# A change to a kernel

A Trainium2 kernel in raw Bass. Each change is traced through the code before it is run; then its result is given, and at the end why.

## The inputs

From the reference program:

~~~python
D_MODEL = 1024
BATCH = 1
SEQ = 256
DEPTH = 2
N_HEADS = 16
HEAD_DIM = D_MODEL // N_HEADS
N_A_LAYERS = DEPTH // 2
N_B_LAYERS = DEPTH - N_A_LAYERS
Q_BLOCK = 128
DILATED_GROUPS = ((128, 1), (512, 4), (2048, 16))
N_GROUPS = len(DILATED_GROUPS)
NUM_BUCKETS = 32
MAX_DISTANCE = 2048
D_FF = -(-8 * D_MODEL // (3 * 256)) * 256
RMS_EPS = 1e-6
NEG_INF = -1e30
kernel_name = "yoco_stickbreak_dilated_hybrid"
_drawn_inputs = setup_inputs
def setup_inputs(seed: int = 0) -> dict:
    key = jax.random.key(seed)
    ks = jax.random.split(key, 12)
    f32 = jnp.float32
    d = D_MODEL
    x = jax.random.normal(ks[0], (BATCH, SEQ, d), f32)
    norm_gains = 1.0 + 0.1 * jax.random.normal(ks[1], (DEPTH, 4, d), f32)
    w_qkv_a = jax.random.normal(ks[2], (N_A_LAYERS, d, 3 * d), f32) * d ** -0.5
    w_o_a = jax.random.normal(ks[3], (N_A_LAYERS, d, d), f32) * d ** -0.5
    g_kv = 1.0 + 0.1 * jax.random.normal(ks[4], (d,), f32)
    w_kv_b = jax.random.normal(ks[5], (d, N_GROUPS * 2 * d), f32) * d ** -0.5
    w_q_b = jax.random.normal(ks[6], (N_B_LAYERS, d, N_GROUPS * d), f32) * d ** -0.5
    w_o_b = jax.random.normal(ks[7], (N_B_LAYERS, d, d), f32) * d ** -0.5
    rel_bias = 0.5 * jax.random.normal(ks[8], (NUM_BUCKETS, N_HEADS), f32)
    w_gate_up = jax.random.normal(ks[9], (DEPTH, d, 2 * D_FF), f32) * d ** -0.5
    w_down = jax.random.normal(ks[10], (DEPTH, D_FF, d), f32) * D_FF ** -0.5
    return {"x": x, "norm_gains": norm_gains, "w_qkv_a": w_qkv_a, "w_o_a": w_o_a,
            "g_kv": g_kv, "w_kv_b": w_kv_b, "w_q_b": w_q_b, "w_o_b": w_o_b,
            "rel_bias": rel_bias, "w_gate_up": w_gate_up, "w_down": w_down}
def setup_inputs(seed=0):
    import zlib
    import numpy as np
    out = dict(_drawn_inputs(seed))
    spreads = {}
    factors = {}
    for name, (base, spread) in spreads.items():
        noise = np.random.default_rng([zlib.crc32(name.encode()), seed]).standard_normal(out[name].shape)
        drawn = base * np.exp(spread * noise) if base else spread * noise
        out[name] = __import__('jax').numpy.asarray(drawn.astype(out[name].dtype))
    for name, factor in factors.items():
        out[name] = (out[name] * factor).astype(out[name].dtype)
    return out
~~~

## The kernel

This version passes the check below. Parts that the changes do not touch are left out, as marked.

~~~python
import math
import numpy as np
import concourse.bass as bass
from concourse import mybir
from contextlib import ExitStack
D = 1024
SEQ = 256
P = 128
NT = SEQ // P
KT = D // P
NH = 16
DH = D // NH
# ... lines 13 to 18 left out
R = GROUPS[1][1]
# ... lines 20 to 22 left out
EPS = 1e-6
SCALE = DH ** -0.5
OUTSIDE = -1e30
LOWEST = -3e38
HALF = D // 2
UNIT = 2048
RAW = 3
# ... lines 30 to 36 stand in the diff
WOB0 = B0 + 6 * PAIRS
FB0 = WOB0 + 4
UNITS = FB0 + 3 * STEPS
def shape_constants():
    i = np.arange(P)
    eye = np.eye(P, dtype=np.float32)
    later = (i[:, None] > i[None, :]).astype(np.float32)
# ... lines 44 to 63 left out
def build(nc, x, norm_gains, w_qkv_a, w_o_a, g_kv, w_kv_b, w_q_b, w_o_b, rel_bias, w_gate_up, w_down,
# ... lines 65 to 69 left out
    qkv_dram = w_qkv_a[0].rearrange("(k p) (c n) -> p c k n", p=P, c=3)
# ... lines 71 to 77 left out
    with ExitStack() as ctx:
        def sb(name, shape, dt=F32):
            return ctx.enter_context(nc.sbuf_tensor(name, shape, dt))
        def sem(name):
            return ctx.enter_context(nc.semaphore(name))
        bands = [bass.AP(bias_rows.tensor, bias_rows.offset + 2 * RUN * r,
                         [[(2 * R - 1) * 2 * RUN, NH], [1, RUN], [2 * RUN, R], [1, RUN]]) for r in range(R)]
        raw = sb("raw", [P, RAW, UNIT])
        w_hi = sb("w_hi", [P, CUT, UNIT], F32R)
        w_lo = sb("w_lo", [P, CUT, UNIT], F32R)
        xt = sb("xt", [P, 2, KT, SEQ], F32R)
# ... lines 89 to 93 left out
        gains = sb("gains", [P, 9 * KT])
# ... lines 95 to 101 left out
        def carve(n, at=None):
            end[0] = (end[0] if at is None else at) + n
            assert end[0] <= WORK
            return work[:, end[0] - n:end[0]]
        gain_in = carve(P, 0)
        select_in = carve(R * 2 * RUN)
        rel_in = carve(NH)
        mask_in = carve(NG * 2 * P)
        bias_out = carve(R * 2 * RUN)
        WA = 3 * P
        qa = carve(SEQ)
        ka = carve(SEQ)
        va = carve(NT * 2 * P).rearrange("p (t n) -> p t n", t=NT)
        later = carve(P)
        strict = carve(P)
        at = end[0]
        ell, spl, arg, wts = (carve(2 * WA).rearrange("p (h n) -> p h n", h=2) for _ in range(4))
        in_xkv = [xkv[:, n, :, :].rearrange("p k s -> p (k s)") for n in range(2)]
# ... lines 120 to 125 stand in the diff
        silu = carve(NT * FC).rearrange("p (t n) -> p t n", t=NT)
        hid = carve(NT * FC).rearrange("p (t n) -> p t n", t=NT)
        qb = carve(NG * SEQ, 0).rearrange("p (g n) -> p g n", g=NG)
        kb = carve(NG * SEQ).rearrange("p (g n) -> p g n", g=NG)
        vb = [carve(NT * NG * P).rearrange("p (t n) -> p t n", t=NT) for _ in range(2)]
        prob = [carve(NT * WB) for _ in range(2)]
        turned = prob
        both_bias = carve(SEQ + WB + 2 * WB)
        bias = [both_bias[:, (SEQ + WB) * b:(SEQ + WB) * b + 2 * WB] for b in range(2)]
        band = carve(NT * SEQ).rearrange("p (t s) -> p t s", t=NT)
        own_band = carve(RUN).rearrange("p (o n) -> p o n", o=1)
        whole = carve(SEQ)
        low = ob[:, :, :].rearrange("p t n -> p (t n)")
        def column(first):
            return lambda n, t: stat[:, first + NT * n + t:first + NT * n + t + 1]
        x_sq, x_rs, h_sq0, h_sq1, h_rs = (column(8 * c) for c in range(5))
        h_sq = (h_sq0, h_sq1)
        peak, npeak, total, inv = (stat[:, 40 + 4 * c:44 + 4 * c] for c in range(4))
        ps = ctx.enter_context(nc.psum_tensor("ps", [P, 8 * 512], F32))
        def bank(b, lo=0, n=512):
            return ps[:, 512 * b + lo:512 * b + lo + n]
        def two_heads(b, n):
            return bank(b, 0, 2 * n).rearrange("p (h n) -> p h n", h=2)
        def banks(b, m, n):
# ... lines 150 to 156 stand in the diff
        eye_in, ones_in, later_in, strict_in, gain_in_s, bias_in, mask_in_s = (sem(n) for n in (
            "eye_in", "ones_in", "later_in", "strict_in", "gain_in", "bias_in", "mask_in"))
        post_in, band_in, bias_stored, out_stored = (sem(n) for n in (
            "post_in", "band_in", "bias_stored", "out_stored"))
        zeros_made = sem("zeros_made")
        gain_done, gain_made, bias_done, bias_out_made, mask_made, expo_made = (sem(n) for n in (
            "gain_done", "gain_made", "bias_done", "bias_out_made", "mask_made", "expo_made"))
        x_made, delta_made, xsq_made, hsq_made, xrs_made, hrs_made, mean_made = (sem(n) for n in (
            "x_made", "delta_made", "xsq_made", "hsq_made", "xrs_made", "hrs_made", "mean_made"))
        xt_done, xt_hi, xt_made, diag_made, rows_done, rows_made = (sem(n) for n in (
            "xt_done", "xt_hi", "xt_made", "diag_made", "rows_done", "rows_made"))
        acc_done = sem("acc_done")
        ot_hi, ot_made = sem("ot_hi"), sem("ot_made")
        z_done, r_done, pva_done = (sem(n) for n in ("z_done", "r_done", "pva_done"))
        qka_made, va_made, abs_made, exp_made, ell_made = (sem(n) for n in (
            "qka_made", "va_made", "abs_made", "exp_made", "ell_made"))
        spl_made, spl_masked, spl_hi, spl_cut_made, arg_made, stay_made, wts_made, wts_masked = (sem(n) for n in (
            "spl_made", "spl_masked", "spl_hi", "spl_cut_made", "arg_made", "stay_made", "wts_made", "wts_masked"))
        exact_made = sem("exact_made")
        job_done, qkb_made, vb_made, q1_done = (sem(n) for n in ("job_done", "qkb_made", "vb_made", "q1_done"))
        block_done, low_made, low_used = (sem(n) for n in ("block_done", "low_made", "low_used"))
        bias_made, s_done, sum_made, peak_made, prob_made, inv_made, norm_made, pt_done, pt_made, pvb_done = (
            sem(n) for n in ("bias_made", "s_done", "sum_made", "peak_made", "prob_made", "inv_made", "norm_made",
                             "pt_done", "pt_made", "pvb_done"))
        up0_done, silu_made, hid_made, ht_done, ht_hi, ht_made = (sem(n) for n in (
            "up0_done", "silu_made", "hid_made", "ht_done", "ht_hi", "ht_made"))
        block = ctx.enter_context(nc.Block())
        def query_a(p):
            return A0 + (3 * p + 1 if p else 0)
        def value_a(h):
            return A0 + (3 * h if h else 2)
        def size(s):
            return KT * P if s < WOA0 else 4 * NG * P if B0 <= s < WOB0 else UNIT
        def parts(s):
            if B0 <= s < WOB0:
                return NG
            first = FA0 if s < B0 else FB0
            n = s - first
# ... lines 195 to 198 left out
        def store(queue, t, half, r):
            cols = slice(HALF * half, HALF * half + HALF)
            queue.dma_start(by_residue(out[0])[2 * t + r][:, cols], xn[RUN * r:RUN * r + RUN, t, cols]
                            ).then_inc(out_stored, 16)
        BLOCK_BANK = (0, 1, 2, 3, 2, 3)
        def hidden_at(i):
            return slice(2, 4) if i == STEPS - 1 else slice(0, 2)
# ... lines 206 to 209 left out
        def x_turned(n, t, k):
            if n == 2:
                return 8 + 4 * t + k // 2 + 1
            return (4 if n == 1 else 16) + 2 * t + k // 4 + 1
        @block.sync
        def _(sp):
            def load(s, j, shape, src):
# ... lines 217 to 222 stand in the diff
                                 ).then_inc(landed[s % RAW], 16)
            def query_key_a(p, j, cs=range(2)):
                for c in cs:
                    load(query_a(p) + c, j, lambda r: r.rearrange("p (k n) -> p k n", k=KT),
                         qkv_dram[:, c, :, ds(j * (2 * P) + p * P, P)])
            def half_values_a(h, j):
                k4, cols = slice(4 * (h % 2), 4 * (h % 2) + 4), ds(j * (2 * P) + h // 2 * (2 * P), 2 * P)
                load(value_a(h), j, lambda r: r.rearrange("p (k n) -> p k n", k=4), qkv_dram[:, 2, k4, cols])
            def step_a(p, j):
                query_key_a(p, j)
                half_values_a(p + 1, j)
            def pair_b(p, j):
                for n, c in enumerate((2, 1, 0) if p == 0 else (0, 1, 2)):
                    for half in range(2):
                        k4, cols = slice(4 * half, 4 * half + 4), ds(j * P + p * P, P)
                        load(B0 + 6 * p + 2 * n + half, j,
                             lambda r: r.rearrange("p (k g n) -> p k g n", k=4, g=NG),
                             q_dram[:, k4, :, cols] if c == 0 else kv_dram[:, c - 1, k4, :, cols])
# ... lines 241 to 246 left out
            def swiglu(l, s0):
                gate_up(l, s0, 0, 0)
                with sp.Fori(0, (STEPS - 1) // 2) as j:
                    for i in (1, 2):
                        gate_up(l, s0 + 3 * i - 1, i, j)
                        two_rows(s0 + 3 * i + 1, j, down_dram[l][:, ds(j * 4 + 2 * (i - 1), 2), :])
                two_rows(s0 + 3 * STEPS - 1, 0, down_dram[l][:, 2 * STEPS - 2:2 * STEPS, :])
# ... lines 254 to 263 stand in the diff
            sp.dma_start(rel_in[0:BUCKETS, :], rel_bias).then_inc(bias_in, 16)
            sp.dma_start(later, square[:, 1, :]).then_inc(later_in, 16)
# ... lines 266 to 274 stand in the diff
            sp.wait_ge(xt_done, 4)
            sp.wait_ge(xsq_made, NT)
            for r in range(R):
                sp.dma_start(xn[RUN * (r % 2):RUN * (r % 2) + RUN, r // 2, :], by_residue(x[0])[r]).then_inc(x_again, 16)
            swiglu(0, FA0)
            pair_b(0, 0)
            with sp.Fori(0, PAIRS - 1) as j:
# ... lines 282 to 285 left out
            for t in range(NT):
                for half in range(2):
                    sp.wait_ge(x_made, 6 * NT + 2 * t + half + 1)
                    store(sp, t, half, 0)
                    if t == 0:
                        store(sp, t, half, 1)
            sp.wait_ge(out_stored, 64 * NT)
        @block.gpsimd
        def _(pool):
# ... lines 295 to 319 left out
            for t in range(NT):
                inst = pool.tensor_scalar(ob[:, t, :], eye[:, :], x_rs(0, t), None, ALU.mult)
# ... lines 322 to 368 left out
        def _(act):
            def hi(s, j=0):
                act.wait_ge(landed[s % RAW], j * (16 * (parts(s) + parts(s + RAW))) + arrived(s))
                if s >= CUT:
                    act.wait_ge(w_used, j * 6 + (s - CUT + 1))
                act.activation(w_hi[:, s % CUT, 0:size(s)], raw[:, s % RAW, 0:size(s)], ACT.Copy
                               ).then_inc(hi_made, 1)
            def square_h(b, t, last, halves=range(2)):
                for half in halves:
# ... lines 378 to 381 left out
                    else:
                        act.wait_ge(*((acc_done, 2 * b + 2) if half == 0 else (w_used, last + 1)))
                        act.wait_ge(hsq_made, 2 * NT * b + 1 + half)
                    cols = slice(HALF * half, HALF * half + HALF)
                    act.activation(squares[:, cols], ps[:, D * t + HALF * half:D * t + HALF * half + HALF], ACT.Square,
                                   scale=D ** -0.5, accum_out=h_sq[half](b, t)).then_inc(hsq_made, 1)
# ... lines 388 to 392 left out
            def cut_x(n, t, first_bank, dst, gain, ks=range(KT)):
                for k in ks:
                    if k % 4 == 0:
                        act.wait_ge(xt_done, x_turned(n, t, k))
                    act.activation(dst[:, 0, k, P * t:P * t + P], bank(first_bank + k // 4, P * (k % 4), P), ACT.Copy,
                                   scale=gains[:, KT * gain + k:KT * gain + k + 1]).then_inc(xt_hi, 1)
            def cut_xkv(t, ks=range(KT)):
                for k in ks:
                    if k % 2 == 0:
                        act.wait_ge(xt_done, x_turned(2, t, k))
                    act.activation(xkv[:, 0, k, P * t:P * t + P], x_block(k, t), ACT.Copy,
                                   scale=gains[:, KT * 8 + k:KT * 8 + k + 1]).then_inc(xt_hi, 1)
            def cut_xq():
                for k in range(KT):
                    act.activation(xt[:, 0, k, :], x_block(k, 0, NT), ACT.Copy, scale=gains[:, KT * 4 + k:KT * 4 + k + 1]
                                   ).then_inc(xt_hi, NT)
# ... lines 409 to 421 left out
            def attend_a(a, j, between):
# ... lines 423 to 427 left out
                act.activation(ell, ell, ACT.Exp, scale=-1.0).then_inc(exp_made, 1)
                act.wait_ge(exp_made, j * 2 + a + 1)
                act.activation(ell, ell, ACT.Ln, bias=1.0).then_inc(ell_made, 1)
                if a % 2 == 0:
                    act.wait_ge(w_used, j * 6 + value_a(a + 1) + 1)
# ... lines 433 to 437 left out
                act.activation(spl_cut[0], spl, ACT.Copy).then_inc(spl_hi, 1)
# ... lines 439 to 442 left out
            def attend_b(a, j, hh):
                act.wait_ge(peak_made, j * 4 + 2 * a + hh + 1)
                for t in range(NT):
                    c, cols = 2 * hh + t, slice(WB * t, WB * t + WB)
                    inst = act.activation(prob[hh][:, cols], prob[hh][:, cols], ACT.Exp, bias=npeak[:, c:c + 1],
                                          accum_out=total[:, c:c + 1])
                inst.then_inc(prob_made, 1)
            def transposed_b(a, j, hh):
                act.wait_ge(pt_done, j * 4 + 2 * a + hh + 1)
                act.activation(turned[hh], ps[:, 512 * (4 + 2 * hh):512 * (4 + 2 * hh) + NT * WB], ACT.Copy
                               ).then_inc(pt_made, 1)
            def low_b(p, j, n):
                if n % 3 == 2:
                    act.wait_ge(w_used, j * 12 + B0 + 6 * p + 2 * (n // 3) + 2)
# ... lines 457 to 460 left out
                act.activation(low, bank(BLOCK_BANK[n], SEQ, SEQ), ACT.Copy).then_inc(low_made, 1)
            def value_b(p, j, t):
# ... lines 463 to 466 left out
                else:
                    act.wait_ge(w_used, j * 12 + B0 + 6 * p + 6 if p else B0 + 2)
# ... lines 469 to 471 left out
                even, odd = slice(0, RUN), slice(RUN, P)
                act.activation(v[even, 0:2], src[even, 0:2], ACT.Copy, scale=x_rs(2, t)[even])
                act.activation(v[odd, 0:3:2], src[odd, 0:3:2], ACT.Copy, scale=x_rs(2, t)[odd])
                act.activation(v[odd, 1], src[even, 2], ACT.Copy, scale=x_rs(2, t)[even])
                act.activation(v[even, 2], src[odd, 1], ACT.Copy, scale=x_rs(2, t)[odd]).then_inc(vb_made, 1)
# ... lines 477 to 501 left out
            def silu_of(l, s, i, j, t):
                if t == 0:
                    act.wait_ge(up0_done, j * 2 + l * STEPS + i + 1)
                else:
                    act.wait_ge(w_used, j * 6 + s + 2)
                if i >= 1:
                    act.wait_ge(hid_made, j * 4 + 2 * (l * STEPS + i - 1) + t + 1)
                act.activation(silu[:, t, :], bank(4 + t, 0, FC), ACT.Silu, scale=x_rs(2 * l + 1, t)
# ... lines 510 to 518 left out
            def swiglu(l, s0, last_units):
# ... lines 520 to 522 left out
                    if t == 0:
                        hi(s0 + 4)
                swiglu_step(l, s0, 1, 0, range(s0 + 5, s0 + 8))
                with act.Fori(0, (STEPS - 3) // 2) as j:
                    for i in (2, 3):
                        swiglu_step(l, s0, i, j, range(s0 + 3 * i + 2, s0 + 3 * i + 5))
                swiglu_step(l, s0, STEPS - 1, 0, last_units)
# ... lines 530 to 555 stand in the diff
                    act.wait_ge(later_in, 16)
                    act.wait_ge(ones_in, 16)
                    act.activation(later_r, later, ACT.Copy)
                    act.activation(ones_r, ones[:, :], ACT.Copy).then_inc(exact_made, 1)
            def step_a(a, j):
                s = A0 + 3 * a + 7
                attend_a(a, j, [lambda: (hi(s, j), hi(s + 1, j)), lambda: hi(s + 2, j)])
            step_a(0, 0)
            act.preload_act_table_set("natural_log_exp_and_others")
            with act.Fori(0, 2) as j:
                step_a(1, j)
                step_a(2, j)
            step_a(PAIRS - 3, 0)
# ... lines 569 to 592 left out
            with act.Fori(0, 2) as j:
# ... lines 594 to 611 left out
        def _(dve):
            def lo(s, j=0):
                dve.wait_ge(hi_made, j * 6 + s + 1)
                n, c = size(s), s % CUT
                dve.tensor_tensor(w_lo[:, c, 0:n], raw[:, s % RAW, 0:n], w_hi[:, c, 0:n].bitcast(F32), ALU.subtract
                                  ).then_inc(lo_made, 1)
            def cut_x(n, t, first_bank, dst, gain, ks=range(KT)):
                for k in ks:
                    if k % 4 == 0:
                        dve.wait_ge(xt_hi, KT * n + k + 4)
                    dve.scalar_tensor_tensor(dst[:, 1, k, P * t:P * t + P], bank(first_bank + k // 4, P * (k % 4), P),
                                             gains[:, KT * gain + k:KT * gain + k + 1],
                                             dst[:, 0, k, P * t:P * t + P].bitcast(F32), ALU.mult, ALU.subtract
                                             ).then_inc(xt_made, 1)
            def cut_xkv(t, ks=range(KT)):
                for k in ks:
                    if k % 2 == 0:
                        dve.wait_ge(xt_hi, KT * (4 + t) + k + 2)
                    dve.scalar_tensor_tensor(xkv[:, 1, k, P * t:P * t + P], x_block(k, t),
                                             gains[:, KT * 8 + k:KT * 8 + k + 1],
                                             xkv[:, 0, k, P * t:P * t + P].bitcast(F32), ALU.mult, ALU.subtract
                                             ).then_inc(xt_made, 1)
            def cut_xq():
                for k in range(KT):
                    if k % 2 == 0:
                        dve.wait_ge(xt_hi, KT * 6 + NT * (k + 2))
                    dve.scalar_tensor_tensor(xt[:, 1, k, :], x_block(k, 0, NT), gains[:, KT * 4 + k:KT * 4 + k + 1],
                                             xt[:, 0, k, :].bitcast(F32), ALU.mult, ALU.subtract
                                             ).then_inc(xt_made, NT)
            def scale_h(b, t, halves=range(2)):
                dve.wait_ge(post_in, 16 * (b + 1))
                for half in halves:
                    n, cols = 2 * (NT * b + t) + half + 1, slice(HALF * half, HALF * half + HALF)
# ... lines 645 to 647 left out
                    dve.tensor_tensor(delta[:, cols], bank(2 * t + half), post[:, cols], ALU.mult
                                      ).then_inc(delta_made, 1)
            def update(b, t, halves=range(2)):
                for half in halves:
                    n, cols = 2 * (NT * b + t) + half + 1, slice(HALF * half, HALF * half + HALF)
# ... lines 653 to 657 left out
                    dve.scalar_tensor_tensor(xn[:, t, cols], delta[:, cols], h_rs(b, t), xn[:, t, cols],
                                             ALU.mult, ALU.add).then_inc(x_made, 1)
            def boundary(b, s, gain):
# ... lines 661 to 663 left out
                cut_x(n, 0, 6, xt, gain, range(4))
                scale_h(b, 1, [0])
                cut_x(n, 0, 6, xt, gain, range(4, 8))
                scale_h(b, 1, [1])
                update(b, 1)
                cut_x(n + 1, 1, 0, xt, gain)
                lo(s)
            def make_diagonal(n):
                dve.wait_ge(xrs_made, NT * n + NT)
                for t in range(NT):
                    inst = dve.tensor_scalar(ob[:, t, :], eye[:, :], x_rs(n, t), None, ALU.mult)
# ... lines 675 to 679 left out
            def cut_ot(k, src, n):
# ... lines 681 to 683 left out
                dve.tensor_tensor(lo_, src, hi_.bitcast(F32), ALU.subtract).then_inc(ot_made, 1)
# ... lines 685 to 690 left out
            def scores_a(a, j):
# ... lines 692 to 695 left out
                dve.tensor_tensor(diagonals(spl), diagonals(spl), strict4, ALU.mult).then_inc(spl_masked, 1)
                dve.scalar_tensor_tensor(arg, z, 0.0, ell, ALU.min, ALU.subtract).then_inc(arg_made, 1)
                dve.wait_ge(spl_hi, j * 2 + a + 1)
                dve.tensor_tensor(spl_cut[1], spl, spl_cut[0].bitcast(F32), ALU.subtract).then_inc(spl_cut_made, 1)
            def stay_a(a, j):
                dve.wait_ge(arg_made, j * 2 + a + 1)
                dve.wait_ge(r_done, j * 2 + a + 1)
                for lo_, n, b in ((0, SEQ, 5), (SEQ, P, 6)):
                    part = arg[:, :, lo_:lo_ + n]
                    inst = dve.tensor_tensor(part, part, two_heads(b, n), ALU.subtract)
                inst.then_inc(stay_made, 1)
            def mask_a(a, j):
# ... lines 708 to 714 stand in the diff
                s = A0 + 3 * p + 4
                if p >= 2:
                    outputs_a(p - 2, j)
                scores_a(p - 1, j)
                take_qk_a(p, j)
                stay_a(p - 1, j)
                lo(s, j)
                mask_a(p - 1, j)
                lo(s + 1, j)
                lo(s + 2, j)
# ... lines 725 to 727 left out
            def take_first_pair():
                dve.wait_ge(job_done, 2)
                dve.tensor_tensor(kb[:, 0:2, :], two(0), rows2, ALU.mult).then_inc(qkb_made, 1)
                lo(B0 + 6)
                dve.wait_ge(job_done, 3)
                dve.tensor_tensor(kb[:, 2, :], bank(1, 0, SEQ), rows[:, :], ALU.mult)
                dve.scalar_tensor_tensor(qb[:, 0, :], bank(1, SEQ, SEQ), SCALE, rows[:, :], ALU.mult, ALU.mult
                                         ).then_inc(qkb_made, 1)
                lo(B0 + 7)
                dve.wait_ge(q1_done, 1)
                dve.scalar_tensor_tensor(qb[:, 1, :], bank(0, 0, SEQ), SCALE, rows[:, :], ALU.mult, ALU.mult)
                dve.wait_ge(w_used, B0 + 6)
                dve.scalar_tensor_tensor(qb[:, 2, :], bank(1, 0, SEQ), SCALE, rows[:, :], ALU.mult, ALU.mult
                                         ).then_inc(qkb_made, 1)
            def take_block(p, j, n):
# ... lines 743 to 747 left out
                if n < NG:
                    inst = dve.scalar_tensor_tensor(qb[:, n, :], whole, SCALE, rows[:, :], ALU.mult, ALU.mult)
                else:
                    inst = dve.tensor_tensor(kb[:, n - NG, :], whole, rows[:, :], ALU.mult)
                inst.then_inc(qkb_made, 1)
            def scored(hh, t):
                c = 2 * hh + t
                return dve.tensor_tensor_reduce(
                    out=prob[hh][:, WB * t:WB * t + WB], in0=bank(2 + 2 * hh + t, 0, WB), in1=bias[hh][:, SEQ * t:SEQ * t + WB],
                    scale=1.0, scalar=LOWEST, op0=ALU.add, op1=ALU.max, accum_out=peak[:, c:c + 1])
            def peaks(a, j):
# ... lines 759 to 768 left out
                for hh in range(2):
                    cols = slice(2 * hh, 2 * hh + 2)
                    dve.wait_ge(sum_made, h + hh + 1)
                    dve.tensor_scalar(npeak[:, cols], peak[:, cols], -1.0, None, ALU.mult).then_inc(peak_made, 1)
            def normalize(a, j, hh):
                h = j * 4 + 2 * a + hh
                cols = slice(2 * hh, 2 * hh + 2)
                dve.wait_ge(prob_made, h + 1)
                dve.reciprocal(inv[:, cols], total[:, cols]).then_inc(inv_made, 1)
                dve.wait_ge(inv_made, h + 1)
                for t in range(NT):
                    c, part = 2 * hh + t, prob[hh][:, WB * t:WB * t + WB]
                    inst = dve.tensor_scalar(part, part, inv[:, c:c + 1], None, ALU.mult)
# ... lines 782 to 785 left out
            def step_b(p, j):
# ... lines 787 to 790 left out
                if p == 1:
                    lo(s + 3, jj)
                take_block(p, j, 0)
                lo(s + 4, jj)
# ... lines 795 to 798 left out
                lo(s + 5, jj)
                take_block(p, j, 3)
                lo(s + 6, jj)
                take_block(p, j, 4)
                lo(s + 7, jj)
                take_block(p, j, 5)
                lo(s + 8, jj)
                lo(s + 9, jj)
            def gated(l, i, j, t):
# ... lines 808 to 811 left out
                dve.scalar_tensor_tensor(hid[:, t, :], bank(4 + t, FC, FC), x_rs(2 * l + 1, t), silu[:, t, :],
                                         ALU.mult, ALU.mult).then_inc(hid_made, 1)
            def cut_hidden(l, i, j):
# ... lines 815 to 819 left out
                dve.tensor_tensor(ot[:, 1, k, :], src, ot[:, 0, k, :].bitcast(F32), ALU.subtract
                                  ).then_inc(ht_made, 1)
            def swiglu_step(l, i, j, units):
                if i > 1:
                    lo(units[0], j)
                cut_hidden(l, i - 1, j)
                gated(l, i, j, 0)
                if i == 1:
                    lo(units[0])
                if len(units) > 1:
                    lo(units[1], j)
                gated(l, i, j, 1)
                if len(units) > 2:
                    lo(units[2], j)
            def swiglu(l, s0, last_units):
                gated(l, 0, 0, 0)
                lo(s0 + 3)
                gated(l, 0, 0, 1)
                lo(s0 + 4)
                swiglu_step(l, 1, 0, range(s0 + 5, s0 + 8))
                with dve.Fori(0, (STEPS - 3) // 2) as j:
                    for i in (2, 3):
# ... lines 842 to 874 stand in the diff
            dve.tensor_copy(bias_out[0:NH, :], ps[0:NH, 3 * 512:4 * 512]).then_inc(bias_out_made, 1)
            lo(A0 + 4)
            lo(A0 + 5)
            lo(A0 + 6)
            dve.wait_ge(strict_in, 16)
            step_a(1, 0)
            with dve.Fori(0, 2) as j:
                step_a(2, j)
                step_a(3, j)
            step_a(PAIRS - 2, 0)
# ... lines 885 to 888 left out
            lo(WOA0 + 1)
# ... lines 890 to 892 left out
            lo(WOA0 + 2)
            stay_a(PAIRS - 1, 0)
            lo(WOA0 + 3)
# ... lines 896 to 899 left out
            lo(FA0)
            lo(FA0 + 1)
# ... lines 902 to 904 left out
            for u in range(1, 4):
                lo(B0 + u)
# ... lines 907 to 915 left out
            lo(B0 + 4)
            make_diagonal(2)
            lo(B0 + 5)
# ... lines 919 to 921 left out
            lo(B0 + 8)
            step_b(1, 0)
            step_b(2, 0)
            with dve.Fori(0, 2) as j:
# ... lines 926 to 932 left out
            lo(FB0)
            outputs_b(PAIRS - 1, 0)
            lo(FB0 + 1)
# ... lines 936 to 942 left out
        def _(pe):
            mm = nc.tensor.matmul
            def by_x(out, xs, ws, start, stop):
                mm(out, xs[0], ws[0], start=start, stop=False)
                mm(out, xs[0], ws[1], start=False, stop=False)
                return mm(out, xs[1], ws[0], start=False, stop=stop)
            def by_w(out, ws, xs, start, stop):
                mm(out, ws[0], xs[0], start=start, stop=False)
                mm(out, ws[0], xs[1], start=False, stop=False)
                return mm(out, ws[1], xs[0], start=False, stop=stop)
            def cut_unit(s, **dims):
                n = size(s)
                spec = "p (k g n) -> p k g n" if "g" in dims else "p (k n) -> p k n"
                return [w[:, s % CUT, 0:n].rearrange(spec, **dims) for w in (w_hi, w_lo)]
            def transpose_x(n, t, first_bank, halves=range(2)):
                for half in halves:
                    pe.wait_ge(x_made, 2 * (NT * (n - 1) + t) + half + 1)
                    for k in range(4 * half, 4 * half + 4):
                        to = x_block(k, t) if n == 2 else bank(first_bank + half, P * (k % 4), P)
                        inst = pe.transpose(to, xn[:, t, P * k:P * k + P], eye[:, :])
                        if k % 4 == 3 or n == 2 and k % 2:
                            inst.then_inc(xt_done, 1)
            def spread_rows(use):
                pe.wait_ge(diag_made, use)
                for t in range(NT):
                    inst = mm(bank(use, P * t, P), ones[:, :], ob[:, t, :], start=True, stop=True)
# ... lines 969 to 987 stand in the diff
                    pe.wait_ge(arg_made, j * 2 + a)
                for hh in range(2):
                    rows_ = slice(DH * hh, DH * hh + DH)
                    mm(bank(3 + hh, 0, SEQ), ka[rows_, 0:P], qa[rows_, :], start=True, stop=True)
                    inst = mm(bank(3 + hh, SEQ, P), ka[rows_, P:SEQ], qa[rows_, P:SEQ], start=True, stop=True)
                inst.then_inc(z_done, 1)
# ... lines 994 to 1000 stand in the diff
                    for t in range(NT):
                        out, xs = bank(2, 2 * P * t, 2 * P), [xt[:, n, 4 * half + k, P * t:P * t + P] for n in range(2)]
                        mm(out, xs[0], w[0][:, k, :], start=not half and k == 0 and t == 0, stop=False,
                           skip_group_check=True)
                        mm(out, xs[0], w[1][:, k, :], start=False, stop=False, skip_group_check=True)
                        inst = mm(out, xs[1], w[0][:, k, :], start=False, stop=half == 1 and k == 3, skip_group_check=True)
                if k == 3:
                    inst.then_inc(w_used, 1)
            def sums_a(a, j):
# ... lines 1010 to 1012 left out
                for out_, w, cols in ((two_heads(5, SEQ), later_r, slice(0, SEQ)),
                                      (two_heads(5, SEQ)[:, :, P:SEQ], ones_r, slice(SEQ, WA)),
                                      (two_heads(6, P), later_r, slice(SEQ, WA))):
                    for n in range(2):
                        inst = mm(out_, w, spl_cut[n][:, :, cols], start=w is later_r and n == 0,
                                  stop=n == 1 and cols.stop == WA, skip_group_check=True)
                inst.then_inc(r_done, 1)
            def outputs_a(a, j):
# ... lines 1021 to 1024 left out
                for hh in range(2):
                    out = ps[DH * hh:DH * hh + DH, 7 * 512:7 * 512 + SEQ]
                    v = P * (a % 2) + DH * hh
                    mm(out, va[:, 0, v:v + DH], wts[:, hh, 0:SEQ], start=True, stop=False,
                       skip_group_check=True)
                    inst = mm(out[:, P:SEQ], va[:, 1, v:v + DH], wts[:, hh, SEQ:WA],
                              start=False, stop=True, skip_group_check=True)
                inst.then_inc(pva_done, 1)
            def step_a(p, j):
                scores_a(p - 1, j)
                if p >= 2:
                    outputs_a(p - 2, j)
                project_a(p, j, 0, 0, 0)
                project_a(p, j, 1, 0, SEQ)
                sums_a(p - 1, j)
                values_a(p + 1, j)
            def out_proj(s0, n0, t, ks):
                for k in ks:
                    s = s0 + k // 2
                    pe.wait_ge(lo_made, s + 1)
                    pe.wait_ge(ot_made, n0 + k + 1)
                    w = cut_unit(s, k=2)
                    for half in range(2):
                        if s0 == WOA0 and t == 1 and k == 0 and half == 1:
                            pe.wait_ge(arg_made, PAIRS)
                        inst = by_x(bank(2 * t + half), [ot[:, n, k, P * t:P * t + P] for n in range(2)],
                                    [v[:, k % 2, HALF * half:HALF * half + HALF] for v in w], k == 0, k == KT - 1)
                        if k == KT - 1 and half == 1 - t:
                            inst.then_inc(acc_done, 1)
                    if t == 1 and k % 2:
                        inst.then_inc(w_used, 1)
            def up(l, s, i, j, t, ks=range(KT)):
                if i >= 1:
                    pe.wait_ge(hid_made, j * 4 + 2 * (l * STEPS + i - 1) + t + 1)
                for k in ks:
                    if k % 4 == 0:
                        pe.wait_ge(lo_made, j * 6 + s + k // 4 + 1)
                    w = cut_unit(s + k // 4, k=4)
                    if i == 0:
                        pe.wait_ge(xt_made, (2 + 6 * l) * KT + KT * t + k + 1)
                    inst = by_x(bank(4 + t), [xt[:, n, k, P * t:P * t + P] for n in range(2)],
                                [v[:, k % 4, :] for v in w], k == 0, k == KT - 1)
                    if t == 1 and k % 4 == 3:
                        inst.then_inc(w_used, 1)
# ... lines 1069 to 1079 left out
            def down_part(l, s, i, j, t, parts_):
                pe.wait_ge(lo_made, j * 6 + s + 1)
# ... lines 1082 to 1090 left out
            def down(l, s, i, j):
                down_part(l, s, i, j, 0, FH)
                down_part(l, s, i, j, 1, FH).then_inc(w_used, 1)
            def last_steps(l, s0, ahead=None):
# ... lines 1095 to 1104 left out
                down_part(l, s + 2, last - 1, 0, 1, FH[2:]).then_inc(w_used, 1)
# ... lines 1106 to 1109 left out
                down_part(l, s + 3, last, 0, 1, [(1, 1)]).then_inc(w_used, 1)
# ... lines 1111 to 1128 left out
            def columns_b(p, jj, c, g, b, col):
                x_ = xt if c == 0 else xkv
                for k in range(KT):
                    s = B0 + 6 * p + 2 * (c if p else 2 - c) + k // 4
                    if k % 4 == 0:
                        pe.wait_ge(lo_made, jj * 6 + s + 1)
                        w = cut_unit(s, k=4, g=NG)
                    if p == 0 and c == 0 and g == 0:
                        pe.wait_ge(xt_made, 6 * KT + NT * (k + 1))
                    inst = by_w(bank(b, col, SEQ), [v[:, k % 4, g, :] for v in w], [x_[:, n, k, :] for n in range(2)],
                                k == 0, k == KT - 1)
                    if g == NG - 1 and k % 4 == 3:
                        inst.then_inc(w_used, 1)
                return inst
            def wide_b(p, jj, c, g, b):
                x_, first = xt if c == 0 else xkv, B0 + 6 * p + 2 * c
                w = [cut_unit(first + half, k=4, g=NG) for half in range(2)]
                both = bank(b).rearrange("p (n s) -> p n s", n=2)
                for k in range(KT):
                    if k % 4 == 0:
                        pe.wait_ge(lo_made, jj * 6 + first + k // 4 + 1)
                    mm(both, w[k // 4][0][:, k % 4, g, :], x_[:, :, k, :], start=k == 0, stop=False, skip_group_check=True)
                for k in range(KT):
                    inst = mm(bank(b, 0, SEQ), w[k // 4][1][:, k % 4, g, :], x_[:, 0, k, :], start=False, stop=k == KT - 1,
                              skip_group_check=True)
                    if g == NG - 1 and k % 4 == 3:
                        inst.then_inc(w_used, 1)
                return inst
            def values_b(p, jj, t, ks=range(KT)):
                for k in ks:
                    s = B0 + 6 * p + (4 if p else 0) + k // 4
                    if k % 4 == 0:
                        pe.wait_ge(lo_made, jj * 6 + s + 1)
                    w = cut_unit(s, k=4)
                    if p == 0:
                        pe.wait_ge(xt_made, (4 + t) * KT + k + 1)
                    inst = by_x(bank(t, 0, NG * P),
                                [xkv[:, n, k, P * t:P * t + P] for n in range(2)], [v[:, k % 4, :] for v in w], k == 0, k == KT - 1)
                    if t == 1 and k % 4 == 3:
                        inst.then_inc(w_used, 1)
                if t == 0 and k == KT - 1:
                    inst.then_inc(job_done, 1)
            def scores_b(a, j):
                heads = [slice(DH * hh, DH * hh + DH) for hh in range(2)]
                def every(t, at_):
                    for hh, r in enumerate(heads):
                        mm(bank(2 + 2 * hh + t, at_, SEQ), qb[r, 0, P * t:P * t + P], kb[r, 0, :],
                           start=True, stop=True, skip_group_check=True)
                def own(t, g, at_):
                    for run in range(2):
                        tokens, to = slice(P * t + RUN * run, P * t + RUN * run + RUN), slice(RUN * run, RUN * run + RUN)
                        for hh, r in enumerate(heads):
                            inst = mm(bank(2 + 2 * hh + t, at_ + RUN * (g - 1), RUN)[to, :], qb[r, g, tokens],
# ... lines 1182 to 1202 left out
            def outputs_b(a, j):
                pe.wait_ge(vb_made, j * 4 + 2 * a + 2)
                pe.wait_ge(pt_made, j * 4 + 2 * a + 2)
                for kt in range(NT):
                    for hh in range(2):
                        mm(bank(7, 0, SEQ)[DH * hh:DH * hh + DH, :], vb[a % 2][:, kt, DH * hh:DH * hh + DH],
                           turned[hh][:, SEQ * kt:SEQ * kt + SEQ], start=kt == 0, stop=False, skip_group_check=True)
                for r in range(R):
                    for hh in range(2):
                        v = P * (1 + r % 2) + DH * hh
                        inst = mm(bank(7, RUN * r, RUN)[DH * hh:DH * hh + DH, :], vb[a % 2][:, r // 2, v:v + DH],
# ... lines 1214 to 1236 left out
            def keep_busy(n):
                for _ in range(n):
                    mm(bank(2, 0, SEQ), rows[:, 0:P], rows[:, :], start=True, stop=True)
            pe.wait_ge(zeros_made, 1)
            keep_busy(5)
            pe.wait_ge(eye_in, 16)
            pe.wait_ge(gain_in_s, 16 * 2)
            pe.transpose(bank(3, 0, 9 * KT), gain_in[0:9 * KT, :], eye[0:9 * KT, 0:9 * KT]).then_inc(gain_done, 1)
            for t in range(NT):
                pe.wait_ge(x_in[t], 16)
                for k in range(KT):
# ... lines 1248 to 1258 stand in the diff
               start=True, stop=True).then_inc(bias_done, 1)
            values_a(0, 0)
            values_a(1, 0)
            pe.wait_ge(bias_out_made, 1)
            pe.wait_ge(exact_made, 1)
            step_a(1, 0)
            step_a(2, 0)
            with pe.Fori(0, 2) as j:
                step_a(3, j)
                step_a(4, j)
# ... lines 1269 to 1271 left out
            project_a(last, 0, 0, 0, 0)
            project_a(last, 0, 1, 0, SEQ)
# ... lines 1274 to 1308 left out
            with pe.Fori(0, 3) as j:
# ... lines 1310 to 1340 left out
~~~

## The check

Each version is built for the chip and then run in the instruction-level simulator with its race detector on. The run must end, and the outputs must be finite and agree with the reference within bounds. A version can fail by a data race, a semaphore race, a deadlock, NaN or inf, wrong values, a read of memory that it has not written, or a refusal by the build. The simulator fills memory that was never written with NaN and refuses most reads of bytes that still belong to an earlier tile.

## Change 1, to the kernel above

~~~diff
--- before.py
+++ after.py
@@ -30,7 +30,7 @@
 CUT = 6
 WORK = 6848
 WB = SEQ + (NG - 1) * RUN
-A0 = 0
+A0 = -2
 WOA0 = A0 + 3 * PAIRS
 FA0 = WOA0 + 4
 B0 = FA0 + 3 * STEPS
@@ -120,6 +120,8 @@
         spl_cut = [v[:, 0:2 * WA].rearrange("p (h n) -> p h n", h=2) for v in in_xkv]
         later_r, ones_r = (v[:, 2 * WA:2 * WA + P] for v in in_xkv)
         squares_a = carve(D, at)
+        xf = carve(KT * SEQ).rearrange("p (k s) -> p k s", k=KT)
+        first_w = [raw[:, 1 + c, 0:KT * P].rearrange("p (k n) -> p k n", k=KT) for c in range(2)]
         post = carve(D, 0)
         delta = carve(D)
         squares = carve(D)
@@ -150,7 +152,8 @@
             return ps[:, 512 * b:512 * (b + m)].rearrange("p (m n) -> p m n", m=m)[:, :, 0:n]
         landed = [sem(f"landed{r}") for r in range(RAW)]
         hi_made, lo_made = sem("hi_made"), sem("lo_made")
-        first_in, first_hi, first_lo = sem("first_in"), sem("first_hi"), sem("first_lo")
+        first_in, first_used = [sem(f"first_in{n}") for n in range(3)], sem("first_used")
+        xf_act, xf_dve = sem("xf_act"), sem("xf_dve")
         w_used = sem("w_used")
         x_again = sem("x_again")
         x_in = [sem(f"x_in{t}") for t in range(NT)]
@@ -217,6 +220,8 @@
                 dst = raw[:, s % RAW, 0:size(s)]
                 if s >= RAW:
                     sp.wait_ge(lo_made, j * 6 + (s - RAW + 1))
+                elif s >= 1:
+                    sp.wait_ge(first_used, s)
                 d, n = shape(dst), parts(s)
                 for c in range(n):
                     sp.dma_start(d[:, :, c, :] if n > 1 else d, src[:, :, c, :] if n > 1 else src
@@ -254,10 +259,9 @@
             sp.dma_start(eye[:, :], square[:, 0, :]).then_inc(eye_in, 16)
             for t in range(NT):
                 sp.dma_start(xn[:, t, :], x_dram[t]).then_inc(x_in[t], 16)
-            first = raw[:, 0, 0:KT * P].rearrange("p (k n) -> p k n", k=KT)
-            sp.dma_start(first[:, 0:4], qkv_dram[:, 0, 0:4, 0:P]).then_inc(first_in, 16)
-            sp.dma_start(first[:, 4:8], qkv_dram[:, 0, 4:8, 0:P]).then_inc(landed[0], 16)
-            query_key_a(0, 0, [1])
+            sp.dma_start(first_w[0][:, 0:4], qkv_dram[:, 0, 0:4, 0:P]).then_inc(first_in[0], 16)
+            sp.dma_start(first_w[0][:, 4:8], qkv_dram[:, 0, 4:8, 0:P]).then_inc(first_in[1], 16)
+            sp.dma_start(first_w[1], qkv_dram[:, 1, :, 0:P]).then_inc(first_in[2], 16)
             half_values_a(0, 0)
             sp.dma_start(ones[:, :], square[:, 3, :]).then_inc(ones_in, 16)
             sp.dma_start(select_in[0:BUCKETS, :], select).then_inc(bias_in, 16)
@@ -266,9 +270,11 @@
             sp.dma_start(strict, square[:, 2, :]).then_inc(strict_in, 16)
             half_values_a(1, 0)
             sp.dma_start(mask_in, mask).then_inc(mask_in_s, 16)
-            with sp.Fori(0, 3) as j:
-                step_a(1, j)
-                step_a(2, j)
+            step_a(1, 0)
+            step_a(2, 0)
+            with sp.Fori(0, 2) as j:
+                step_a(3, j)
+                step_a(4, j)
             query_key_a(PAIRS - 1, 0)
             for u in range(4):
                 two_rows(WOA0 + u, 0, wo_dram[0][:, 2 * u:2 * u + 2, :])
@@ -530,26 +536,21 @@
             act.dma_start(gain_in[0:8 * KT, :], gain_rows).then_inc(gain_in_s, 16)
             act.dma_start(gain_in[8 * KT:9 * KT, :], g_kv.rearrange("(k p) -> k p", p=P)).then_inc(gain_in_s, 16)
             act.preload_act_table_set("natural_log_exp_and_others")
-            def cut_both(b):
+            def turned_x(b):
                 act.wait_ge(xt_done, b + 1)
                 for k in (2 * b, 2 * b + 1):
-                    act.activation(xt[:, 0, k, :], bank(4 + b, SEQ * (k % 2), SEQ), ACT.Copy, scale=gains[:, k:k + 1]
-                                   ).then_inc(xt_hi, 2)
-            def hi_half(s, half):
-                act.wait_ge(*((first_in, 16) if (s, half) == (0, 0) else (landed[s], 16)))
-                cols = slice(HALF * half, HALF * half + HALF)
-                act.activation(w_hi[:, s, cols], raw[:, s, cols], ACT.Copy).then_inc(hi_made if half else first_hi, 1)
+                    inst = act.activation(xf[:, k, :], bank(4 + b, SEQ * (k % 2), SEQ), ACT.Copy, scale=gains[:, k:k + 1])
+                inst.then_inc(xf_act, 1)
             act.wait_ge(gain_done, 1)
             act.activation(gains[:, :], bank(3, 0, 9 * KT), ACT.Copy).then_inc(gain_made, 1)
             act.wait_ge(gain_made, 1)
-            cut_both(0)
-            hi_half(0, 0)
-            cut_both(1)
-            cut_both(2)
-            hi_half(0, 1)
-            cut_both(3)
-            hi_half(1, 0)
-            hi_half(1, 1)
+            turned_x(0)
+            turned_x(2)
+            for half in range(2):
+                act.wait_ge(xf_act, half + 1)
+                act.wait_ge(xf_dve, half + 1)
+                ks = slice(4 * half, 4 * half + 4)
+                act.activation(xt[:, 0, ks, :], xf[:, ks, :], ACT.Copy).then_inc(xt_hi, 4 * NT)
             for u in range(2, 7):
                 hi(A0 + u)
                 if u == 3:
@@ -708,7 +709,7 @@
                 dve.wait_ge(wts_made, j * 2 + a + 1)
                 dve.tensor_tensor(diagonals(wts), diagonals(wts), strict4, ALU.mult).then_inc(wts_masked, 1)
             def take_qk_a(p, j):
-                dve.wait_ge(w_used, j * 6 + query_a(p) + 2)
+                dve.wait_ge(*((w_used, j * 6 + query_a(p) + 2) if p else (first_used, 2)))
                 dve.scalar_tensor_tensor(qa, bank(0, 0, SEQ), SCALE, rows[:, :], ALU.mult, ALU.mult)
                 dve.tensor_tensor(ka, bank(0, SEQ, SEQ), rows[:, :], ALU.mult).then_inc(qka_made, 1)
             def step_a(p, j):
@@ -842,33 +843,29 @@
                         swiglu_step(l, i, j, range(s0 + 3 * i + 2, s0 + 3 * i + 5))
                 swiglu_step(l, STEPS - 1, 0, last_units)
             dve.memset(rows[:, :], 0.0).then_inc(zeros_made, 1)
-            def cut_both(b):
-                dve.wait_ge(xt_hi, 4 * (b + 1))
+            def turned_x(b):
+                dve.wait_ge(xt_done, b + 1)
                 for k in (2 * b, 2 * b + 1):
-                    dve.scalar_tensor_tensor(xt[:, 1, k, :], bank(4 + b, SEQ * (k % 2), SEQ), gains[:, k:k + 1],
-                                             xt[:, 0, k, :].bitcast(F32), ALU.mult, ALU.subtract).then_inc(xt_made, 2)
-            def lo_half(s, half):
-                dve.wait_ge(*((hi_made, s + 1) if half else (first_hi, s + 1)))
-                cols = slice(HALF * half, HALF * half + HALF)
-                dve.tensor_tensor(w_lo[:, s, cols], raw[:, s, cols], w_hi[:, s, cols].bitcast(F32), ALU.subtract
-                                  ).then_inc(lo_made if half else first_lo, 1)
-            for t in range(NT):
+                    inst = dve.tensor_scalar(xf[:, k, :], bank(4 + b, SEQ * (k % 2), SEQ), gains[:, k:k + 1], None, ALU.mult)
+                inst.then_inc(xf_dve, 1)
+            def square_first(t):
                 dve.wait_ge(x_in[t], 16)
                 if t:
                     dve.wait_ge(xsq_made, t)
                 dve.tensor_tensor_reduce(out=squares_a, in0=xn[:, t, :], in1=xn[:, t, :], scale=1.0 / D, scalar=0.0,
                                          op0=ALU.mult, op1=ALU.add, accum_out=x_sq(0, t)).then_inc(xsq_made, 1)
+            square_first(0)
             dve.wait_ge(gain_made, 1)
-            cut_both(0)
-            lo_half(0, 0)
-            cut_both(1)
-            cut_both(2)
-            lo_half(0, 1)
-            cut_both(3)
-            lo_half(1, 0)
-            lo_half(1, 1)
+            turned_x(1)
+            turned_x(3)
+            square_first(1)
+            for half in range(2):
+                dve.wait_ge(xt_hi, 4 * NT * (half + 1))
+                ks = slice(4 * half, 4 * half + 4)
+                dve.tensor_tensor(xt[:, 1, ks, :], xf[:, ks, :], xt[:, 0, ks, :].bitcast(F32), ALU.subtract
+                                  ).then_inc(xt_made, 4 * NT)
+            lo(A0 + 2)
             take_rows(1)
-            lo(A0 + 2)
             take_qk_a(0, 0)
             lo(A0 + 3)
             dve.wait_ge(bias_done, 1)
@@ -969,19 +966,24 @@
                 inst.then_inc(rows_done, 1)
             def project_a(p, j, c, b, col, ks=range(KT)):
                 s = query_a(p) + c
-                halved = p == 0
-                if not halved:
-                    pe.wait_ge(lo_made, j * 6 + s + 1)
+                pe.wait_ge(lo_made, j * 6 + s + 1)
                 w = cut_unit(s, k=KT)
                 for k in ks:
-                    if halved and k % 4 == 0:
-                        pe.wait_ge(*((lo_made, s + 1) if k else (first_lo, s + 1)))
-                    if p == 0 and c == 0:
-                        pe.wait_ge(xt_made, 2 * k + 2)
                     inst = by_w(bank(b, col, SEQ), [v[:, k, :] for v in w], [xt[:, n, k, :] for n in range(2)],
                                 k == 0, k == KT - 1)
                 if k == KT - 1:
                     inst.then_inc(w_used, 1)
+            def first_columns(c):
+                for k in range(KT):
+                    if c == 0:
+                        if k % 2 == 0:
+                            pe.wait_ge(xf_dve if k % 4 else xf_act, k // 4 + 1)
+                        if k % 4 == 0:
+                            pe.wait_ge(first_in[k // 4], 16)
+                    elif k == 0:
+                        pe.wait_ge(first_in[2], 16)
+                    inst = mm(bank(0, SEQ * c, SEQ), first_w[c][:, k, :], xf[:, k, :], start=k == 0, stop=k == KT - 1)
+                inst.then_inc(first_used, 1)
             def scores_a(a, j):
                 pe.wait_ge(qka_made, j * 2 + a + 1)
                 if a >= 1:
@@ -994,7 +996,9 @@
             def values_a(h, j, ks=range(4)):
                 s, half = value_a(h), h % 2
                 pe.wait_ge(lo_made, j * 6 + s + 1)
-                if h and not half:
+                if h == 0:
+                    pe.wait_ge(xt_made, KT * NT)
+                elif not half:
                     pe.wait_ge(va_made, j + h // 2)
                 w = cut_unit(s, k=4)
                 for k in ks:
@@ -1248,11 +1252,11 @@
                     inst = pe.transpose(bank(4 + k // 2, SEQ * (k % 2) + P * t, P), xn[:, t, P * k:P * k + P], eye[:, :])
                     if t and k % 2:
                         inst.then_inc(xt_done, 1)
-            keep_busy(4)
-            project_a(0, 0, 0, 0, 0)
+            keep_busy(1)
+            first_columns(0)
+            first_columns(1)
             pe.wait_ge(ones_in, 16)
             spread_rows(1)
-            project_a(0, 0, 1, 0, SEQ)
             pe.wait_ge(bias_in, 32)
             pe.wait_ge(gain_made, 1)
             mm(ps[0:NH, 3 * 512:4 * 512], rel_in[0:BUCKETS, :], select_in[0:BUCKETS, :],
~~~

### Trace

1. Hunks in order.
 - `A0 = -2`: shifts every unit number by two, so slots `s % RAW` and `s % CUT` and all counts of `lo_made`, `hi_made`, `w_used`, `landed` move.
 - `xf`, `first_w`: a 2048-column view of `work`, and views of `raw` slots 1 and 2.
 - Semaphores: `first_in` becomes three; `first_used`, `xf_act`, `xf_dve` are new; `first_hi`, `first_lo` go.
 - SP `load`: units 1 and 2 wait on `first_used`.
 - SP start: the first query and key weights go to `first_w`; the load loop is peeled by two steps.
 - ACT: `turned_x` and two wide copies into `xt[:, 0]`.
 - DVE: `take_qk_a(0)` waits on `first_used`; `turned_x`, `square_first`, two wide subtractions; `lo(A0 + 2)` precedes `take_rows(1)`.
 - PE: `project_a` loses its halves, `first_columns` is new in bank 0, `values_a(0)` waits on `xt_made`, `keep_busy(1)`.

2. Does the renumbering give each unit a unique number from 0? `value_a(0)` = -2+2 = 0, `value_a(1)` = 1, `query_a(1)` = 2 (units 2, 3), `value_a(2)` = 4, `query_a(2)` = 5, 6, `value_a(3)` = 7, and so on to `query_a(7)` = 20, 21, with `WOA0` = 22. Units -2 and -1 would be `query_a(0)`; the printed callers of `load` and `project_a` with p = 0 are gone, and `take_qk_a` uses `query_a(p)` only `if p`. Each printed loop trip still moves six units (or the twelve of two pairs), so the slots stay fixed across trips.

3. Does `w_used` still equal unit + 1? `first_columns` raises `first_used` only. `values_a(0)` gives 1 (unit 0), `values_a(1)` 2, then `step_a(1)` projects units 2, 3 for 3, 4 and `values_a(2)` gives 5. `take_qk_a(1)` waits `query_a(1) + 2` = 4, which matches. ACT's wait `value_a(a + 1) + 1` at a = 0 is 2, which matches. `hi_made` and `lo_made` start with `hi(0)` and `lo(0)`, so `lo(s)` waiting s+1 is right.

4. Cut slots. ACT's prologue makes `hi(0)` to `hi(4)`; `step_a(0, 0)` makes s = 5, 6, 7. Unit 5 uses fresh slot 5; unit 6 waits `w_used` 1, unit 7 waits 2. The loop begins at s = 8, so the static test `s >= CUT` is right on every trip.

5. Raw slots. `first_w[0]` is slot 1, `first_w[1]` slot 2. Unit 0 takes slot 0, unused. Unit 1 waits `first_used` 1, raised by the last matmul of c = 0, which read all of `first_w[0]`. Unit 2 waits 2, after c = 1. Unit 3 waits `lo_made` 1. PE waits `first_in[0]` at k = 0, `first_in[1]` at k = 4 and `first_in[2]` for c = 1, one DMA of 16 each, so no semaphore is shared by loads in flight. Every write is ordered by a wait.

6. The peeled SP loop: steps 1, 2, then (3, 4) with j = 0 and columns advanced by `2 * P` for j = 1, which is steps 5, 6. `half_values_a(7)` comes from step 6, `query_key_a(7)` follows. In the loop s starts at 8, so `lo_made` waits apply; with the old loop, unit 2 would have taken the static `first_used` branch on every trip. All units are loaded once.

7. `arrived` and part of `parts` are left out. `parts` uses `s - FA0`, whose values for these units (-26 to -1) are a subset of the old ones, and the old unit 0 also put 16 on `landed[0]`. Each of these units still adds 16 once. The body of `arrived` cannot be checked here.

8. Space for `xf`. `RUN` and `NG` are defined in left-out lines; `select_in` fills a 512-column matmul and there are three groups, so RUN = 64 and NG = 3 with R = 4. Sums: 128, 640, 656, 1424, 1936, then `qa` 2192, `ka` 2448, `va` 2960, `later` 3088, `strict` 3216 = `at`. Four blocks of 768 end at 6288. `squares_a` is 3216 to 4240, `xf` 4240 to 6288, below 6848. `post = carve(D, 0)` resets afterwards.

9. `xf` shares bytes with `spl`, `arg`, `wts`. Who overwrites it first? `attend_a(0)` on ACT and `scores_a(0)` on DVE, behind scores whose PE part waits `qka_made`. DVE raises that after its subtractions of `xf` and after `first_used` 2, so PE's reads are over; ACT's reads are its own, and DVE waited `xt_hi` 16 for them. The chain `qka_made` to `z_done` orders the writers after all readers.

10. Is every part of `xf` written before it is read? ACT writes k 0, 1 (`xf_act` 1) and 4, 5 (2); DVE writes 2, 3 (`xf_dve` 1) and 6, 7 (2). PE at k = 0, 2, 4, 6 waits `xf_act` 1, `xf_dve` 1, `xf_act` 2, `xf_dve` 2. ACT's wide copy waits both at half + 1, its own included, and DVE's subtraction waits `xt_hi` 8 then 16, behind that copy. The Trainium skill's Vector engine page warns that the drain does not make a same-engine read after write safe; here DVE's own `xf` write is covered by `xf_dve` through ACT to `xt_hi`.

11. Totals: `xt_hi` 2 × 8 = 16, `xt_made` 16 = `KT * NT`, both as before, so later waits such as `KT * n + k + 4` hold. `values_a(0)` waits 16; later projections follow it in PE's queue.

12. PSUM. ACT reads banks 4 and 6, DVE 5 and 7, each after the `xt_done` that ends its bank's transposes, so no two engines meet in a bank. Banks 3 to 6 are rewritten after PE waited `xf_act` 2, `xf_dve` 2 and `gain_made`. In bank 0 the second group's `start` clears bits over the whole bank, per the Trainium skill's PSUM page, but the first group is complete and its data stays. DVE reads bank 0 after `first_used` 2; the next write follows `qka_made`.

13. Legality: `first_columns` multiplies fp32 `raw` by `xf`, N = 256, in one bank. `ka` and `qa` from the same `work` already feed matmuls. `tensor_scalar` takes one PSUM tensor and a [P, 1] gain. The fp32 product replaces a three-term split, so the value is no worse.

14. Is there a cycle? DVE: `turned_x(1)`, `turned_x(3)` need only transposes and gains; `square_first(1)` needs x; `xt_hi` needs ACT; `lo(0)` needs unit 0, issued without a wait. `take_rows(1)` needs PE's `spread_rows`, which needs `ones_in`, issued before unit 1's wait, and the diagonal from Pool (its early lines are left out), fed by both `xsq_made`. ACT's `hi(1)`, `hi(2)` need `first_used`; `hi(3)` needs `lo(0)`; `hi(4)` needs `lo(1)`, which needs only `hi(1)`. PE's `bias_in` 32 also lies ahead of SP's first wait. No cycle closes.

15. Forecast: nothing found fails. The riskiest new access is unit 1 and 2 loads over `first_w`, closed by `sp.wait_ge(first_used, s)`; next is `xf` under `spl` and `arg`, closed by the `qka_made` chain. The remaining doubt is the unseen `arrived` and Pool lines. A pass is expected.

Verdict before the run: it passes the check (chance of passing: 87 in 100).

### Result

The version passed the check. It also gave the right result on a Trainium2 chip.

## Why change 1 passed

A near version failed with a data race:

~~~text
RaceCondition: Single-core race (core 0)
WRITE(raw) without proper synchronization with prior op WRITE(raw) that updates landed2 to 32, but this WRITE only waited on landed2 >= 16. Both are SDMA packets (numbered per (queue, engine) ring, over the whole run, in the order their producers registered them): prior is packets on HWDGE queue of SP (qSPDynamicHW) engines 0,1,2,3,4,5,6,7,8,9,10,11,12,13,14,15 (#17 on engine 0); current is packets on HWDGE queue of SP (qSPDynamicHW) engines 0,1,2,3,4,5,6,7,8,9,10,11,12,13,14,15 (#20 on engine 0): same ring (engine 0), but no packet from #17 up to (not including) #20 carries DMB or WB, and a b [cut]
[cut]
~~~

From that version to this one:

~~~diff
--- before.py
+++ after.py
@@ -271,7 +271,9 @@
             half_values_a(1, 0)
             sp.dma_start(mask_in, mask).then_inc(mask_in_s, 16)
-            with sp.Fori(0, 3) as j:
-                step_a(1, j)
-                step_a(2, j)
+            step_a(1, 0)
+            step_a(2, 0)
+            with sp.Fori(0, 2) as j:
+                step_a(3, j)
+                step_a(4, j)
             query_key_a(PAIRS - 1, 0)
             for u in range(4):
~~~

The easiest place to break is the SP load loop. In `load`, `if s >= RAW` is tested in Python on the unit number of the first trip, so one branch serves every trip. Renumbered, `step_a(1, j)` begins at unit 2, which is below `RAW` = 3 and takes `sp.wait_ge(first_used, s)`.

In the near version that call sat inside `sp.Fori(0, 3)`. On trip 1 the same instruction loads unit 8 into raw slot 2, still waiting only for `first_used` 2, which was met long before. The previous writer of slot 2 is unit 5, whose landing takes `landed2` to 32. SP knew only `landed2 >= 16`, because unit 5's own load had waited for `lo_made` 3, behind unit 2's landing. The message shows those two numbers and two raw writes on SP's ring; it does not name units, but SP's printed loads, counted from 0, put unit 5 at #17 and unit 8 at #20, the message's two packet numbers.

Here steps 1 and 2 are peeled, and the loop starts with `step_a(3, j)`, units 8 to 13. All exceed `RAW`, so the load of unit 8 on trip 0 waits for `lo_made` 6, and the same instruction, loading unit 14 on trip 1, waits for 12. The rule comes from the code; the DMA page adds that a shared ring does not order two DMAs.

The trace in hindsight. The forecast was right. Step 6 decided it: it saw that in the old loop unit 2 would take the `first_used` branch on every trip, which is the near version's fault.

Step 14 is false in "which needs only hi(1)": on DVE, `lo(A0 + 3)`, unit 1, also stands behind `take_rows(1)` and `take_qk_a(0, 0)`, which waits for `first_used` 2. No cycle follows, since PE reaches both without unit 1.

Steps 7 and 14 rested on the left-out `arrived` and Pool lines, and step 9 on partly unseen bodies. The passing run settles those doubts for the simulator, and the chip's right result shows no harm from them in that run. That the fp32 product is "no worse" in step 13 was not measured separately.

To carry over. When units are renumbered under a runtime loop, check each build-time test on the unit number, such as `if s >= RAW`, against the later trips: the branch chosen for the first trip's unit is reused, so a first-use wait without a loop term protects only that trip.
